# A change to a kernel

A Trainium2 kernel in Tile. Each change is traced through the code before it is run; then its result is given, and at the end why.

## The inputs

From the reference program:

~~~python
D_MODEL = 1024
BATCH = 1
SEQ = 512
DEPTH = 1
ATTN_HEADS = 8
ATTN_HEAD_DIM = 64
ATTN_WIDTH = ATTN_HEADS * ATTN_HEAD_DIM
KV_RANK = 256
IDX_HEADS = 8
IDX_DIM = 64
TOPK_MAX = 256
ATTN_QBLOCK = 64
N_BUCKETS = 32
MAX_DISTANCE = 128
SSM_HEADS = 16
SSM_HEAD_DIM = 64
SSM_INNER = SSM_HEADS * SSM_HEAD_DIM
SSM_GROUPS = 2
SSM_STATE = 128
CONV_WIDTH = 4
CONV_CH = SSM_INNER + 2 * SSM_GROUPS * SSM_STATE
SSD_CHUNK = 128
N_EXPERTS = 32
TOP_K = 4
D_EXPERT = D_MODEL
SWIGLU_LIMIT = 7.0
SWIGLU_ALPHA = 1.702
MOE_BLOCK = 128
EPS = 1e-6
SPLIT_SIZES = (ATTN_WIDTH, KV_RANK, IDX_HEADS * IDX_DIM, IDX_DIM, IDX_HEADS, SSM_INNER, CONV_CH, SSM_HEADS, 2 * D_MODEL)
D_IN = sum(SPLIT_SIZES)
DEPTH_2 = 2
N_MIXERS = 2
RMS_EPS = 1e-6
LN_EPS = 1e-5
CHUNK = 128
A_WIDTH = 2 * D_MODEL
A_GROUPS = 8
A_GROUP_DIM = A_WIDTH // A_GROUPS
B_WIDTH = 3 * D_MODEL // 2
B_HEADS = 12
B_HEAD_DIM = B_WIDTH // B_HEADS
RG_C = 8.0
N_A_LAYERS = (DEPTH_2 + 1) // 2
N_B_LAYERS = DEPTH_2 // 2
def setup_inputs(seed=0):
    out = dict(first_inputs(seed))
    for name, value in second_inputs(seed + 1).items():
        if name != "x":
            out[name + "_2"] = value
    return out
def setup_inputs(seed=0):
    import zlib
    import numpy as np
    out = dict(_drawn_inputs(seed))
    spreads = {}
    factors = {'rel_bias': 2.952,
     'kv_norm': 8.0,
     'q_norm': 8.0,
     'k_norm': 8.0,
     'idx_k_ln_w': 8.0,
     'idx_k_ln_b': 8.0,
     'conv_b': 5.358,
     'd_skip': 19.211,
     'ssm_norm': 3.635,
     'b_router': 4.434,
     'b_gu': 8.0,
     'b_dn': 8.0,
     'a_ln_w_2': 4.409,
     'a_ln_b_2': 25.623,
     'a_b_s_2': 3.338,
     'b_gate_a_b_2': 64.0,
     'b_gate_x_b_2': 31.614}
    for name, (base, spread) in spreads.items():
        noise = np.random.default_rng([zlib.crc32(name.encode()), seed]).standard_normal(out[name].shape)
        drawn = base * np.exp(spread * noise) if base else spread * noise
        out[name] = __import__('jax').numpy.asarray(drawn.astype(out[name].dtype))
    for name, factor in factors.items():
        out[name] = (out[name] * factor).astype(out[name].dtype)
    return out
~~~

## The kernel

This version passes the check below. Parts that the changes do not touch are left out, as marked.

~~~python
import math
from contextlib import ExitStack, contextmanager
import numpy as np
import concourse.bass as bass
import concourse.tile as tile
from concourse import mybir
from concourse._compat import with_exitstack
F32 = mybir.dt.float32
F32R = mybir.dt.float32r
I32 = mybir.dt.int32
U32 = mybir.dt.uint32
AF = mybir.ActivationFunctionType
OP = mybir.AluOpType
AX = mybir.AxisListType
P = 128
D = 1024
S = 512
NT = 4
KD = 8
NE = 32
NEG = -1.0e30
MARK = -(2.0 ** 126)
FILL = -(1.5 * 2.0 ** 127)
# ... lines 24 to 30 stand in the diff
    large = 16 + (np.log(nf / np.float32(16)) / np.float32(math.log(8.0)) * np.float32(16)).astype(np.int32)
    large = np.minimum(large, 31)
    return np.where(n < 16, n, large)
def constants():
    i = np.arange(P)
    parts = {}
    parts["ident"] = np.eye(P)
# ... lines 38 to 60 left out
def moe_constants():
    i = np.arange(P)
    parts = {}
    parts["iota128"] = np.broadcast_to(i, (P, P))
# ... lines 65 to 70 left out
def rank_constants():
# ... lines 72 to 74 left out
    parts["half"] = i[:, None] // 64
    parts["rows"] = np.where(i[:, None] // 64 == np.arange(2), i[:, None] % 32, -1)
# ... lines 77 to 80 left out
    parts["cap"] = np.broadcast_to(np.where(np.arange(NE) < NBIG, P, P // 2), (P, NE))
    return packed(parts)
def packed(parts):
    off, cols = {}, []
    n = 0
    for k, v in parts.items():
        v = np.asarray(v, np.float32).reshape(P, -1)
        off[k] = (n, v.shape[1])
        cols.append(v)
# ... lines 90 to 107 left out
def column_groups(kinds):
    n = {"c": 0, "g": 0}
    order = []
    for k in kinds:
        order.append((k, n[k]))
# ... lines 113 to 127 left out
def layout(a):
# ... lines 129 to 164 left out
    o["w_router"] = a["w_router"][0].reshape(KD, P, NE).transpose(1, 0, 2).reshape(P, KD * NE)
    off, cols, n = {}, [], 0
    for k, v in prm.items():
        v = np.asarray(v).reshape(P, -1)
        off[k] = (n, v.shape[1])
        cols.append(v)
        n += v.shape[1]
    o["prm"] = np.ascontiguousarray(np.concatenate(cols, 1))
    tok = lambda w: groups(w, 512).reshape(-1, P, w.shape[0] // 512, 2048).transpose(0, 2, 1, 3).reshape(-1, P, 2048)
    w = a["a_w_in_2"][0]
    o["wv"] = tok(w[:, 2048:4096])
    o["wug"] = np.stack([groups(w[:, :2048], 256), groups(w[:, 4096:], 256)], 1).reshape(16, P, 2048)
    o["wa_out"] = tok(a["a_w_out_2"][0])
    o["wxg"] = groups(a["b_w_in_2"][0], 256)
    o["wb_out"] = tok(a["b_w_out_2"][0])
    gw = np.stack([a["b_gate_a_w_2"][0], a["b_gate_x_w_2"][0]], 1)
    o["wgate"] = gw.reshape(3, 4, 2, P, P).transpose(0, 3, 1, 2, 4).reshape(3, P, 1024)
    o["ws"] = a["a_w_s_2"][0].transpose(2, 0, 1).reshape(P, 1024)
# ... lines 183 to 210 left out
class Kern:
    def __init__(self, ctx, tc, I, off, out, dbg=None, upto="end"):
        self.ctx, self.tc, self.nc, self.I, self.off, self.out = ctx, tc, tc.nc, I, off, out
        self.dbg, self.upto = dbg or {}, upto
        self.sb = ctx.enter_context(tc.tile_pool(name="sb", bufs=1))
        self.ps = ctx.enter_context(tc.tile_pool(name="ps", bufs=4, space=bass.MemoryType.PSUM))
        self.dr = ctx.enter_context(tc.tile_pool(name="dr", bufs=1, space=bass.MemoryType.DRAM))
# ... lines 218 to 226 left out
    def t(self, shape, tag, bufs=1, dt=F32):
        self.cnt += 1
        return self.sb.tile(shape, dt, tag=tag, bufs=bufs, name=f"{tag}_{self.cnt}")
    def pt(self, shape, tag, bufs=1, dt=F32):
        self.cnt += 1
        return self.cur.tile(shape, dt, tag=tag, bufs=bufs, name=f"{tag}_{self.cnt}")
# ... lines 233 to 241 left out
    def inorder(self, on=True):
# ... lines 243 to 245 left out
        last = None
        for i in traced[start:] if on else ():
            if i.engine == mybir.EngineType.DVE:
                if last is not None:
                    self.tc.add_manual_dep(i, last.name, mybir.DependencyInfo(mybir.DependencyClass.NoSync, mybir.DependencyReason.DATA), reason="in order")
                last = i
# ... lines 252 to 255 left out
    def small(self, shape, dt=F32, bufs=2):
# ... lines 257 to 260 left out
    def bank(self, tag="at", shape=(P, 512), dt=F32):
        self.cnt += 1
        return self.ps.tile(list(shape), dt, tag=tag, bufs=4, name=f"{tag}_{self.cnt}")
    def c(self, name):
        if name in COFF:
            o, n = COFF[name]
            return self.cst[:, o:o + n]
        o, n = COFF1[name]
        return self.cst1[:, o:o + n]
# ... lines 270 to 276 left out
        raw = self.t([P, 2048], tag, bufs)
        self.nc.sync.dma_start(raw[:, :n], ap)
        return raw
    def split(self, raw, n=2048, c0=0, pool=False):
        nc = self.nc
        hs, ls = [], []
        for a in range(0, n, 1024):
            m = min(1024, n - a)
            self.nsplit += 1
            if self.nsplit % 4 or not self.hl2:
                h = self.t([P, 1024], "H", 3, F32R)
                l = self.t([P, 1024], "L", 3, F32R)
            else:
                h, l = self.spared([P, 1024], "H2"), self.spared([P, 1024], "L2")
            src = raw[:, c0 + a:c0 + a + m]
            nc.scalar.copy(h[:, :m], src)
            eng = nc.gpsimd if pool and a < 1024 * pool or self.poolmod and self.nsplit % self.poolmod == 0 else nc.vector
            eng.tensor_tensor(l[:, :m], src, h[:, :m].bitcast(F32), op=OP.subtract)
            hs.append(h)
            ls.append(l)
        def f(col, width):
            b, o = divmod(col, 1024)
            return hs[b][:, o:o + width], ls[b][:, o:o + width]
        return f
# ... lines 301 to 309 left out
    def hl(self, dst_h, dst_l, src):
        h = self.nc.scalar.copy(dst_h, src)
        self.nc.vector.tensor_tensor(dst_l, src, dst_h.bitcast(F32), op=OP.subtract)
# ... lines 313 to 315 left out
        shape = list(v.shape)
# ... lines 317 to 319 left out
        nc.vector.tensor_scalar(i, v.bitcast(I32), 1, None, op0=OP.arith_shift_right)
# ... lines 321 to 330 left out
        for step in (self.start, self.mixer, self.moe, self.second):
# ... lines 332 to 335 left out
        nc, I = self.nc, self.I
# ... lines 337 to 354 left out
    def X(self, t, sl=slice(0, D)):
        return self.Xa[t // 2].rearrange("p a b -> p (a b)")[:, (t % 2) * D + sl.start:(t % 2) * D + sl.stop]
    def w4(self, dt=F32, shape=(P, 1024)):
        return self.t(list(shape), "w4", 4, dt)
    def w2(self, dt=F32, shape=(P, 512)):
        return self.t(list(shape), "w2", 6, dt)
    def mixer(self):
        nc, I, c, p = self.nc, self.I, self.c, self.p
# ... lines 363 to 368 left out
        def ht(k, sl=slice(0, S)):
# ... lines 370 to 375 left out
        small = self.bank()
# ... lines 377 to 424 left out
                    nc.tensor.transpose(b[:, j * P:(j + 1) * P], xn[:, (4 * g + j) * P:(4 * g + j + 1) * P], c("ident"))
# ... lines 426 to 465 left out
        nc, I, c, p = self.nc, self.I, self.c, self.p
# ... lines 467 to 471 left out
            nc.tensor.transpose(b[:, t * 88:(t + 1) * 88], sT[:88, t * P:(t + 1) * P], c("ident")[:88, :88])
# ... lines 473 to 476 left out
        nc.vector.tensor_reduce(mean, ki, axis=AX.X, op=OP.add)
# ... lines 478 to 483 left out
        nc.vector.tensor_reduce(var, sq, axis=AX.X, op=OP.add)
# ... lines 485 to 490 left out
            nc.tensor.transpose(b[:, t * P:(t + 1) * P], kc[:, t], c("ident"))
# ... lines 492 to 557 left out
        nc, I, c, p = self.nc, self.I, self.c, self.p
# ... lines 559 to 576 left out
        nc.scalar.dma_start(brs, bass.AP(tensor=brd.tensor, offset=brd.offset, ap=[[0, P], [384, 8], [1, 384]]))
        T = self.xu(shape=(P, 8, 256))
        nc.scalar.dma_start(T, bass.AP(tensor=brs.tensor, offset=brs.offset + 127, ap=[[8 * 384 - 1, P], [384, 8], [1, 256]]))
# ... lines 580 to 586 left out
        def kvt(k, sl=slice(0, S)):
# ... lines 588 to 624 left out
    def qknorm(self, sqq, sqk, sqkv, xhd):
# ... lines 626 to 646 left out
            nc.tensor.transpose(b[:48, t * P:(t + 1) * P], r48[:, t], c("ident"))
        rows = self.w2(F32R)
# ... lines 649 to 710 left out
                nc.tensor.transpose(pb[:, k * P:(k + 1) * P], lg[:, k * P:(k + 1) * P], c("ident"))
# ... lines 712 to 736 left out
    def ssm(self):
        nc, I, c, p = self.nc, self.I, self.c, self.p
# ... lines 739 to 747 left out
        gate = self.dr.tile([12, P, 2, S], F32, name="gate")
# ... lines 749 to 822 left out
            nc.tensor.transpose(b[:2, t * P:(t + 1) * P], r2[:, t], c("ident"))
        rows = self.w2()
# ... lines 825 to 882 left out
        self.hd = self.dr.tile([S, D], F32, name="hd")
# ... lines 884 to 893 left out
        def half(n, t):
            sl = slice(n * 512, (n + 1) * 512)
            x = self.X(t, sl)
            sq = self.w2()
            nc.scalar.activation(sq, x, AF.Square, accum_out=ssq[:, n, t:t + 1])
            b = self.bank()
            for j in range(4):
                nc.tensor.transpose(b[:, j * P:(j + 1) * P], x[:, j * P:(j + 1) * P], c("ident"))
            nc.gpsimd.tensor_tensor(xa[t][:, sl], x, A2[:, sl], op=OP.mult)
            xt = self.w2()
            nc.scalar.copy(xt, b)
            b = self.bank()
            for j in range(4):
                nc.tensor.matmul(b[:, :NE], lhsT=xt[:, j * P:(j + 1) * P], rhs=wra[:, 4 * n + j], start=j == 0, stop=j == 3)
            if n == 0:
                nc.vector.tensor_copy(lg0[:, t], b[:, :NE])
            else:
                b1.append(b)
# ... lines 912 to 972 left out
        (eng or self.nc.sync).dma_start(dst, bass.AP(tensor=row.tensor, offset=row.offset, ap=[[0, P], [1, D]]))
# ... lines 974 to 977 left out
    def steps(self):
        nc, c, p, sm = self.nc, self.c, self.p, self.sm
        N = 64
        x = self.small([P, NT, 16])
        nc.vector.tensor_tensor(x, sm[:, :, 72:88], p("dt_bias")[:, None, :].to_broadcast([P, NT, 16]), op=OP.add)
        x = x.rearrange("p t h -> p (t h)")
        dt = self.pt([P, N], "dt")
        self.softplus(dt, x, 1.0)
        na = self.small([P, 16])
        nc.scalar.activation(na, p("a_log"), AF.Exp)
        dA = self.pt([P, N], "dA")
        nc.vector.scalar_tensor_tensor(dA.rearrange("p (t h) -> p t h", t=NT), dt.rearrange("p (t h) -> p t h", t=NT), -1.0,
                                       na[:, None, :].to_broadcast([P, NT, 16]), op0=OP.mult, op1=OP.mult)
        for _ in range(3):
            yield
        b = self.bank()
        nc.tensor.matmul(b[:, :N], lhsT=c("tri"), rhs=dA, start=True, stop=True)
        ac = self.pt([P, N], "ac")
        nc.vector.tensor_copy(ac, b[:, :N])
        yield
        b = self.bank()
        nc.tensor.transpose(b[:N, :P], ac, c("ident"))
        act = self.w2()
        nc.scalar.copy(act[:N, :P], b[:N, :P])
        acd = self.dr.tile([N, P], F32, name="acd")
        nc.scalar.dma_start(acd, act[:N, :P])
        self.dt, self.ac, self.acd = dt, ac, acd
        yield
    def ssd(self):
        nc, c, p, BC, xs = self.nc, self.c, self.p, self.BC, self.xs
        dt, ac, acd = self.dt, self.ac, self.acd
        rows = {}
# ... lines 1010 to 1029 left out
                    nc.tensor.transpose(b[:, j * P:(j + 1) * P], xs[g][:, j, cs], c("ident"))
# ... lines 1031 to 1069 left out
        def post(ch):
# ... lines 1071 to 1073 left out
            for g in range(2):
                nc.tensor.transpose(b[:, g * P:(g + 1) * P], BC[:, g, cs], c("ident"))
            bt = self.pt([P, 2, P], "bt")
            nc.scalar.copy(bt, b[:, :256].rearrange("p (g i) -> p g i", g=2))
# ... lines 1078 to 1080 left out
            nc.gpsimd.tensor_tensor(xdt, xdt, dec[:, :, None].to_broadcast([P, 16, 64]), op=OP.mult)
            if ch:
# ... lines 1083 to 1085 left out
                nc.gpsimd.tensor_tensor(s3, s3, ea[:, :, None].to_broadcast([P, 16, 64]), op=OP.mult)
# ... lines 1087 to 1109 left out
    def softplus(self, out, x, sign):
        nc = self.nc
        sh = list(x.shape)
# ... lines 1113 to 1126 left out
    def modrest(self):
        nc, I, c = self.nc, self.I, self.c
        self.mrow = self.dr.tile([4, D], F32, name="mrow")
        self.mcol = self.pt([P, 2, KD], "mcol")
        for i in range(4):
            acc = self.pt([P, D], "macc")
            nc.gpsimd.memset(acc, 0.0)
            c0 = i * D
            nc.scalar.dma_start(acc[:1], I["b_ada"][None, 2 * D + c0:2 * D + c0 + D])
            yield
            for kk in range(4):
                raw = self.t([P, 2048], "raw", 4)
                nc.sync.dma_start(raw.rearrange("p (k n) -> p k n", k=2), I["w_ada"][kk * 256:(kk + 1) * 256, c0:c0 + D].rearrange("(k p) n -> p k n", p=P))
                for k in range(2):
                    nc.vector.scalar_tensor_tensor(acc, raw[:, k * D:(k + 1) * D], self.cond[:, 2 * kk + k:2 * kk + k + 1], acc, op0=OP.mult, op1=OP.add)
                yield
            yield
            for h in range(2):
                sl = slice(h * 512, (h + 1) * 512)
# ... lines 1146 to 1161 left out
    def biases(self):
        nc = self.nc
        self.bsd = self.dr.tile([P, 1536], F32, name="bsd")
        for c0, n in ((0, 1024), (1024, 512)):
            b, h = self.w4(), self.w4(F32R)
            nc.sync.dma_start(b[:, :n], self.I["b_moe"][:, c0:c0 + n])
            yield
            nc.scalar.copy(h[:, :n], b[:, :n])
            nc.scalar.mul(b[:, :n], b[:, :n], self.mcc("odd"))
            nc.gpsimd.tensor_scalar(h[:, :n], h[:, :n].bitcast(F32), self.mcc("sign"), None, op0=OP.mult)
            nc.gpsimd.tensor_tensor(b[:, :n], h[:, :n].bitcast(F32), b[:, :n], op=OP.add)
            nc.gpsimd.dma_start(self.bsd[:, c0:c0 + n], b[:, :n])
            yield
    def places(self):
# ... lines 1176 to 1182 left out
        for k in range(4):
            nc.vector.tensor_tensor(es[k], self.mcc("iota128")[:, None, :NE].to_broadcast([P, NT, NE]), xf[:, :, k:k + 1].to_broadcast([P, NT, NE]), op=OP.is_equal)
# ... lines 1185 to 1198 left out
        nc.vector.tensor_reduce(m4[:, 0], m.rearrange("p t e -> p e t"), axis=AX.X, op=OP.add)
        nc.vector.tensor_copy(m4[:, 1:], m4[:, :1].to_broadcast([P, NT - 1, NE]))
# ... lines 1201 to 1203 left out
    def ranks(self):
# ... lines 1205 to 1207 left out
        nc.vector.scalar_tensor_tensor(kr, self.cb[:, :NE], 64.0, self.mcc("keyrow"), op0=OP.mult, op1=OP.add)
        nc.vector.tensor_copy(cc[:, :1], self.cb[:, NE:NE + 1])
        nc.vector.scalar_tensor_tensor(cc[:, 1:2], cc[:, :1], 64.0, self.mcc("keycol"), op0=OP.mult, op1=OP.add)
        nc.vector.tensor_scalar(kr, kr, cc[:, 1:2], None, op0=OP.is_gt)
        nc.vector.tensor_reduce(cc[:, 2:], kr, axis=AX.X, op=OP.add)
        nc.vector.tensor_tensor(cc[:, 2:], cc[:, 2:], self.mcc("off32"), op=OP.add)
        self.perm = self.pt([P, P], "perm")
        nc.vector.tensor_scalar(self.perm, self.mcc("iota128"), cc[:, 2:], None, op0=OP.is_equal)
        self.cc = cc
    def ranked(self, src, dst):
        nc = self.nc
        b = self.bank()
        nc.tensor.transpose(b[:, :P], src.rearrange("p t e -> p (t e)"), self.c("ident"))
        st = self.pt([P, P], "srcT")
        nc.scalar.copy(st, b[:, :P])
# ... lines 1223 to 1225 left out
    def experts(self):
        nc = self.nc
        b = self.bank()
        nc.tensor.matmul(b[:, :NE], lhsT=self.mcc("mod32").to_broadcast([P, P]), rhs=self.perm[:, :NE], start=True, stop=True)
        nc.tensor.matmul(b[:, NE:2 * NE], lhsT=self.cc[:, :1].to_broadcast([P, P]), rhs=self.perm[:, :NE], start=True, stop=True)
        self.eid = self.pt([P, NE], "eid")
        nc.vector.tensor_copy(self.eid, b[:, :NE])
        self.eidi = self.pt([P, NE], "eidi", 1, I32)
        nc.vector.tensor_copy(self.eidi, self.eid)
        self.over = self.pt([P, NE], "over")
        nc.vector.tensor_tensor(self.over, b[:, NE:2 * NE], self.mcc("cap"), op=OP.subtract)
    def gates(self):
        nc, m8 = self.nc, self.m8
        ge = self.small([P, NT, 4])
        nc.vector.tensor_tensor(ge, m8[:, :, :4], m8[:, :, :1].to_broadcast([P, NT, 4]), op=OP.subtract)
        nc.scalar.activation(ge, ge, AF.Exp)
        gs = self.small([P, NT])
        nc.vector.tensor_reduce(gs, ge, axis=AX.X, op=OP.add)
        gr = self.small([P, NT])
        nc.vector.reciprocal(gr, gs)
        nc.vector.tensor_tensor(ge, ge, gr[:, :, None].to_broadcast([P, NT, 4]), op=OP.mult)
        es = [self.es[:, i] for i in range(4)]
        G = self.rt[:, 0]
        gb = lambda k: ge[:, :, k:k + 1].to_broadcast([P, NT, NE])
# ... lines 1250 to 1252 left out
            nc.vector.tensor_tensor(G, G, es[k], op=OP.add)
    def route(self):
        nc = self.nc
        G, m = self.rt[:, 2], self.rt[:, 3]
# ... lines 1257 to 1262 stand in the diff
        nc.vector.tensor_tensor(self.meta[:, :, :, 0], m, self.mcc("tok1")[:, :, None].to_broadcast([P, NT, NE]), op=OP.mult)
        nc.vector.tensor_copy(self.meta[:, :, :, 1], G)
        nc.vector.tensor_tensor(self.meta[:, :, :, 2], G, self.meta[:, :, :, 1].bitcast(F32), op=OP.subtract)
        nc.vector.tensor_copy(self.meta[:, :, :, 3], m)
# ... lines 1267 to 1271 left out
        nc.vector.tensor_reduce(nf, nb, axis=AX.X, op=OP.add)
        ni = self.pt([P, 1], "ovm", 1, I32)
# ... lines 1274 to 1276 left out
    def rows(self, oh):
        nc = self.nc
        hl = self.spared([P, 2, 1024], "hl")
        for g in range(2):
            b = self.bank()
            for j in range(4):
                k = 4 * g + j
                for t in range(NT):
                    nc.tensor.matmul(b[:, j * P:(j + 1) * P], lhsT=self.xa[t][:, k * P:(k + 1) * P], rhs=oh[:, t].bitcast(F32), start=t == 0, stop=t == NT - 1)
# ... lines 1286 to 1296 stand in the diff
        hl = self.spared([P, 2, 1024], "hl")
        for g in range(2):
            b = self.bank()
            for j in range(4):
                k = 4 * g + j
                nc.tensor.transpose(b[:, j * P:(j + 1) * P], src[:, k * P:(k + 1) * P], self.c("ident"))
            sl = slice(g * 512, (g + 1) * 512)
            self.hl(hl[:, 0, sl], hl[:, 1, sl], b)
# ... lines 1305 to 1315 stand in the diff
        return mc[:, o:o + n]
    def slots(self, dst, oh, meta):
        nc = self.nc
        s0, n = dst
        b = self.bank()
        for e in range(n):
            for t in range(NT):
                nc.tensor.matmul(b[:, 4 * e:4 * e + 4], lhsT=oh[e][:, t], rhs=meta[:, t, s0 + e], start=t == 0, stop=t == NT - 1)
# ... lines 1324 to 1326 left out
    def slot_row(self, ms, n):
        nc = self.nc
        u = self.small([P, n])
        nc.vector.tensor_scalar(u, ms[:, :, 0], 0.0, BIG, op0=OP.is_equal, op1=OP.mult)
        nc.vector.scalar_tensor_tensor(u, u, -1.0, ms[:, :, 0], op0=OP.add, op1=OP.add)
        return u
    def onehot(self, r, oh, pos=None, small=False):
        pos = self.pos if pos is None else pos
        return self.nc.vector.tensor_tensor(oh, self.mcc("iota64" if small else "iota128")[:, None, :].to_broadcast([P, NT, P]),
                                            pos[:, :, r:r + 1].to_broadcast([P, NT, P]), op=OP.is_equal)
# ... lines 1337 to 1346 stand in the diff
        nc = self.nc
        bs = [self.bank("mm") for _ in range(4)]
        for k, c0, w, n in pieces:
            w = self.split(w(), n, pool=k in pool)
            x = (hl[:, 0, k * P:(k + 1) * P], hl[:, 1, k * P:(k + 1) * P])
            for i in range(c0 // 512, (c0 + n) // 512):
                self.mm3(bs[i], x, w(i * 512 - c0, 512), k == 0, False)
                if k == KD - 1:
                    nc.tensor.matmul(bs[i], lhsT=sel[:, i // 2], rhs=self.bgu[:, (i % 2) * 512:(i % 2 + 1) * 512], start=False, stop=True)
            self.tick(1)
        return bs
# ... lines 1358 to 1372 stand in the diff
        g, u, s = self.w2(), self.w2(), self.w2()
        nc.vector.tensor_scalar(g, gb, 7.0, None, op0=OP.min)
        nc.scalar.activation(s, g, AF.Sigmoid, scale=1.702)
        nc.vector.tensor_scalar(u, ub, 7.0, -7.0, op0=OP.min, op1=OP.max)
# ... lines 1377 to 1389 stand in the diff
                    nc.tensor.matmul(b[64 * i:64 * i + 64], lhsT=x[:, j, 64 * h:64 * h + 64], rhs=w[:, k % 2 * D + i * 512:k % 2 * D + (i + 1) * 512], start=False, stop=k == KD - 1)
# ... lines 1391 to 1416 stand in the diff
        for n in range(2):
            sl = slice(n * 512, (n + 1) * 512)
            nc.vector.scalar_tensor_tensor(o[:, sl], bs[n], gate, gf[:, sl], op0=OP.mult, op1=OP.mult)
        return o
    def scatter(self, o, tok, small=False):
# ... lines 1422 to 1431 stand in the diff
        for t in range(NT):
            nc.vector.tensor_scalar(rel[:, t:t + 1], tok, float(t * P), None, op0=OP.subtract)
        oh = self.w2(F32R, (P, NT, P))
# ... lines 1435 to 1448 stand in the diff
        raw = self.raw()
        dst = raw if len(ap.shape) == 2 else raw.rearrange("p (k n) -> p k n", k=ap.shape[1])
        d = self.nc.sync.dma_start(dst, ap)
        if self.ahead is None:
            self.tc.keep_in_program_order(d)
        return raw
# ... lines 1455 to 1458 left out
    def moe_start(self):
        nc, I, c = self.nc, self.I, self.c
        self.nraw = 0
        self.phase("moe")
        self.ahead = None
        ahead = [self.wraw(I["w_gu"][0, k * P:(k + 1) * P, :]) for k in range(3)]
        self.spare = {"hl": [self.pt([P, 2, 1024], "hl", 3, F32R)]}
# ... lines 1466 to 1471 stand in the diff
        self.poolmod = 0
        self.spare.update({"H2": [self.pt([P, 1024], "H2", 1, F32R)], "L2": [self.pt([P, 1024], "L2", 1, F32R)]})
        bias = self.pt([P, 1536], "bias", 1, F32R)
        self.bgu, self.bdn = bias[:, :1024], bias[:, 1024:]
        raw = self.pt([P, 2, 1024], "hl", 3, F32R).bitcast(F32).rearrange("p k n -> p (k n)")
        self.tc.keep_in_program_order(nc.sync.dma_start(raw[:, :1536], self.bsd))
        nc.scalar.copy(bias, raw[:, :1536])
        self.ahead = ahead + [self.wraw(I["w_gu"][0, k * P:(k + 1) * P, :]) for k in range(3, KD)]
    def moe(self):
        nc, I, c, p = self.nc, self.I, self.c, self.p
        sel = self.sel0
        oh = self.oh0
        with self.tc.issue_after(self.first.ins):
            hl = self.rows(oh)
# ... lines 1486 to 1492 left out
        def fetch(i):
            r = TURNS[i]
            oh = self.w2(F32R, (P, NT, P))
            self.onehot(r, oh, small=r >= NBIG)
# ... lines 1497 to 1503 stand in the diff
                yield
                self.slot(0, oh)
                fetch(1)
                yield
# ... lines 1508 to 1510 left out
                yield
        def weights(i):
            g, d = I["w_gu"][0], I["w_dn"][0]
            if i:
# ... lines 1515 to 1528 stand in the diff
            else:
                with ExitStack() if i else self.tc.issue_after(self.first.ins):
                    bs = self.up(hl, sel, [(k, 0, lambda k=k: self.wraw(wg(k)), 2 * D) for k in range(KD)], (1, 3, 5) if i else ())
            if i == 0:
                self.rowload(self.gf, self.mrow[3], nc.gpsimd)
                for h in range(2):
                    row = self.mrow[3]
# ... lines 1536 to 1562 stand in the diff
                r = self.rstd(self.ssq, 0, 2)
                xn = [self.scaled(0, r[:, :1], self.nrow)]
                self.second_start()
            for n in range(2):
                x = self.X(t, slice(n * 512, (n + 1) * 512))
                pin(nc.vector.tensor_tensor(x, x, bs[n], op=OP.add))
            if t == NT - 1:
                self.units = self.hunits()
                h = self.normed(0, xn[0], *self.units[:2])
                xn.append(self.scaled(1, r[:, 1:2], self.nrow))
# ... lines 1573 to 1584 left out
    def overflow(self, gf):
        nc, I, tc = self.nc, self.I, self.tc
        nb, tmp = self.nblocks, self.pt([P, NE], "ovt")
        n = nc.values_load(self.nover[:1, :1], min_val=0, max_val=31)
        with tc.For_i(0, n, 1) as i:
# ... lines 1590 to 1594 left out
            nc.vector.tensor_scalar(tmp, cb, self.mcc("iotap"), None, op0=OP.is_le)
            nc.vector.tensor_reduce(tb[:, :1], tmp, axis=AX.X, op=OP.add)
            nc.vector.tensor_tensor(tmp, tmp, nb, op=OP.mult)
            nc.vector.tensor_reduce(tb[:, 1:2], tmp, axis=AX.X, op=OP.add)
            nc.vector.tensor_tensor(tb[:, 1:2], self.mcc("iotap"), tb[:, 1:2], op=OP.subtract)
            for src, dst in ((self.mcc("cap"), None), (self.eid, tb[:, 2:])):
                nc.vector.tensor_scalar(tmp, self.mcc("iota128")[:, :NE], tb[:, :1], None, op0=OP.is_equal)
                nc.vector.tensor_tensor(tmp, tmp, src, op=OP.mult)
                red = self.pt([P, 1], "ovcap") if dst is None else dst
                nc.vector.tensor_reduce(red, tmp, axis=AX.X, op=OP.add)
                if dst is None:
                    nc.vector.scalar_tensor_tensor(tb[:, 1:2], tb[:, 1:2], float(P), red, op0=OP.mult, op1=OP.add)
            ti = self.pt([P, 1], "ovi", 1, I32)
            nc.vector.tensor_copy(ti, tb[:, 2:])
            tbd = self.dr.tile([P, 3], F32, name="tbd")
            tid = self.dr.tile([P, 1], I32, name="tid")
# ... lines 1611 to 1613 left out
            r = tbd[bass.ds(i, 1), :]
            nc.sync.dma_start(row, bass.AP(tensor=r.tensor, offset=r.offset, ap=[[0, P], [1, 3]]))
            ei = self.pt([1, 1], "ove", 1, I32)
            nc.sync.dma_start(ei, tid[bass.ds(i, 1), :])
            ev = nc.sync.value_load(ei[:1, :1], min_val=0, max_val=NE - 1)
            se = self.pt([P, NE], "ovse")
            nc.vector.tensor_scalar(se, self.mcc("iota128")[:, :NE], row[:, :1], None, op0=OP.is_equal)
            big = self.pt([P, NT, NE], "ovbig")
            col = self.pt([P, NT], "ovcol")
            meta = self.pt([P, NT, 1, 4], "ovmeta", 1, F32R)
            sb = se[:, None, :].to_broadcast([P, NT, NE])
            for q in range(4):
                src = self.pos if q == 0 else self.meta[:, :, :, q - 1].bitcast(F32)
                nc.vector.tensor_tensor(big, src, sb, op=OP.mult)
                if q == 0:
                    nc.vector.tensor_reduce(col, big, axis=AX.X, op=OP.add)
                else:
                    red = self.pt([P, NT], "ovred")
                    nc.vector.tensor_reduce(red, big, axis=AX.X, op=OP.add)
# ... lines 1633 to 1636 left out
            oh = self.w2(F32R, (P, NT, P))
            for t in range(NT):
                nc.vector.tensor_scalar(oh[:, t], self.mcc("iota128"), col[:, t:t + 1], None, op0=OP.is_equal)
            u, ms = self.slots((0, 1), [oh], meta)
            gate = self.pt([P, 1], "ovg")
            nc.vector.tensor_tensor(gate, ms[:, :, 1], ms[:, :, 2], op=OP.add)
            sel = self.select(row[:, 2:])
            gi = self.pt([P, 1], "ovgi", 1, I32)
            nc.vector.tensor_copy(gi, u)
            hl = self.transposed(self.gather(gi))
            wg = I["w_gu"][bass.ds(ev, 1)].rearrange("o k n -> (o k) n")
            wd = I["w_dn"][bass.ds(ev, 1)].rearrange("o k n -> (o k) n")
            def piece(ap):
                w = self.pt([P, 2, 1024], "hl", 3, F32R).bitcast(F32)
# ... lines 1651 to 1658 stand in the diff
                    nc.vector.tensor_tensor(x, x, bs[n], op=OP.add)
    def square(self, n, t, ssq):
        sq = self.w2()
        self.nc.scalar.activation(sq, self.X(t, slice(n * 512, (n + 1) * 512)), AF.Square, accum_out=ssq[:, n, t:t + 1])
    def rstd(self, ssq, t, n=1):
# ... lines 1664 to 1666 left out
        nc.vector.tensor_scalar(v, v, 1.0 / D, 1e-6, op0=OP.mult, op1=OP.add)
# ... lines 1668 to 1670 left out
    def hunits(self):
        H = [self.unit(F32R), self.unit(F32R)]
        L = [self.unit(F32R), self.unit(F32R)]
        def ht(k, sl=slice(0, S)):
            return H[k // 4][:, k % 4, sl], L[k // 4][:, k % 4, sl]
        return H, L, ht
    def scaled(self, t, r, row):
        xn = self.w4()
        self.nc.vector.scalar_tensor_tensor(xn, self.X(t), r, row, op0=OP.mult, op1=OP.mult)
        return xn
    def normed(self, t, xn, H, L):
        nc = self.nc
        for g in range(2):
            b = self.bank()
            for j in range(4):
                k = 4 * g + j
                nc.tensor.transpose(b[:, j * P:(j + 1) * P], xn[:, k * P:(k + 1) * P], self.c("ident"))
            sl = slice(t * P, (t + 1) * P)
            h = self.hl(H[g][:, :, sl], L[g][:, :, sl], b.rearrange("p (j t) -> p j t", j=4))
        return h
    def fm(self, ap, ht, nk=KD, tick=0.0):
        w = self.wload(ap)
        bs = [self.bank("mm"), self.bank("mm")]
# ... lines 1694 to 1698 left out
    def halves(self, aps, ht, each):
        ws = [self.wload(ap) for ap in aps]
        bs = [[self.bank("mm"), self.bank("mm")] for _ in aps]
        for i in range(2):
            sl = slice(i * 256, (i + 1) * 256)
            for w, b in zip(ws, bs):
                for k in range(KD):
                    if i == 0 and (b is bs[0] and k == 0 or b is bs[1] and k == 4):
                        each(b is bs[1])
                    for f in range(2):
                        self.mm3(b[f][:, sl], w(k * 256 + f * P, P), ht(k, sl), k == 0, k == KD - 1)
        return bs
    def tm(self, aps, lhs, before=None, after=None):
        bs = [self.bank("mm") for _ in range(NT)]
        n = len(aps)
        def mm(w, kk, j, t):
            self.mm3(bs[t], lhs(4 * kk + j, slice(t * P, (t + 1) * P)), w(j * 512, 512), kk == 0 and j == 0, kk == n - 1 and j == 3)
        if before:
            ws = [self.split(self.load(ap), pool=2) for ap in aps]
            for t in range(NT):
                before(t)
                for kk in range(n):
                    for j in range(4):
                        mm(ws[kk], kk, j, t)
            return bs
        m = n - 2 if after else n
        for kk in range(m):
            w = self.wload(aps[kk])
            for j in range(4):
                for t in range(NT):
                    mm(w, kk, j, t)
        if after:
            ws = [self.wload(ap) for ap in aps[m:]]
            for t in range(NT):
                for kk in range(m, n):
                    for j in range(4):
                        mm(ws[kk - m], kk, j, t)
                after(t, bs[t])
        return bs
    def pair(self, u):
        h, l = self.unit(F32R), self.unit(F32R)
        for j in range(4):
            self.hl(h[:, j], l[:, j], u[:, j])
# ... lines 1742 to 1748 left out
    def second(self):
        nc, I, c = self.nc, self.I, self.c
# ... lines 1751 to 1765 left out
        for n in range(4):
# ... lines 1767 to 1769 left out
            if n == 0:
                ws, sx = self.spatial()
        nm = self.pt([P, NT], "vmean")
        nc.vector.tensor_reduce(nm, sm, axis=AX.X, op=OP.add)
# ... lines 1774 to 1779 left out
        nc.vector.tensor_reduce(var, sm, axis=AX.X, op=OP.add)
# ... lines 1781 to 1786 left out
        for g in range(8):
            ub = self.fm(I["wug"][2 * g], ht)
            us = []
            for b in ub:
                u = self.w2()
                nc.scalar.activation(u, b, AF.Gelu_apprx_tanh)
                us.append(u)
            gb = self.fm(I["wug"][2 * g + 1], ht)
            for f, b in enumerate(gb):
                k = 2 * g + f
                if k % 4 == 0:
                    yu.append(self.unit())
# ... lines 1799 to 1802 left out
                nc.gpsimd.tensor_tensor(us[f], us[f], th, op=OP.mult)
                sb = self.bank()
                for t in range(NT):
                    nc.tensor.matmul(sb[:, t * P:(t + 1) * P], lhsT=vu[k // 4][:, t, (k % 4) * P:(k % 4 + 1) * P], rhs=ws[:, k // 2], start=True, stop=True)
                nc.vector.scalar_tensor_tensor(y.rearrange("p (t i) -> p t i", t=NT), sb.rearrange("p (t i) -> p t i", t=NT), p("a_ln_w")[:, k:k + 1],
                                               sx[:, k, None, :].to_broadcast([P, NT, P]), op0=OP.mult, op1=OP.add)
                nc.vector.scalar_tensor_tensor(y, y, 0.5, us[f], op0=OP.mult, op1=OP.mult)
# ... lines 1810 to 1813 left out
        def residual(n, norm):
            def after(t, b):
                x = self.X(t, slice(n * 512, (n + 1) * 512))
# ... lines 1817 to 1822 left out
        def turned(t):
            if t != 2:
                t0, m = (2, 2) if t == 3 else (t, 1)
                r = self.rstd(ssq, t0, m)
                xn.extend(self.scaled(t0 + i, r[:, i:i + 1], nrow) for i in range(m))
            if t in (1, 2):
                self.normed(t - 1, xn[t - 1], H, L)
        for n in range(2):
            self.tm([I["wa_out"][4 * n + kk] for kk in range(4)], lhs, after=residual(n, turned))
# ... lines 1832 to 1841 left out
        us, hs = {}, []
# ... lines 1843 to 1852 left out
        def gates(q, j):
# ... lines 1854 to 1858 left out
            ah, al = self.w2(F32R), self.w2(F32R)
# ... lines 1860 to 1916 left out
        def last(t):
# ... lines 1918 to 1925 left out
    def spatial(self):
        nc, I, c = self.nc, self.I, self.c
        ws = self.pt([P, 8, P], "ws")
# ... lines 1929 to 1939 left out
        sx = self.unit(shape=(P, 16, P))
# ... lines 1941 to 1952 left out
        nc, I = self.nc, self.I
# ... lines 1954 to 1966 left out
    I = {}
    for name, a in arrays.items():
        I[name] = nc.dram_tensor(f"in_{name}_dram", list(a.shape), mybir.dt.from_np(a.dtype), kind="ExternalInput").ap()
# ... lines 1970 to 1974 left out
~~~

## The check

Each version is built for the chip and then run in the instruction-level simulator with its race detector on. The run must end, and the outputs must be finite and agree with the reference within bounds. A version can fail by a data race, a semaphore race, a deadlock, NaN or inf, wrong values, a read of memory that it has not written, or a refusal by the build. The simulator fills memory that was never written with NaN and refuses most reads of bytes that still belong to an earlier tile. Tile gives a tile its slot at its first write; tiles of one tag take their slots in the order in which the code first writes them, while other ready work may be reordered; a deadlock over slots is found when the kernel is built. The race detector takes semaphore waits and drains, with what follows from them, as order. Queue order serves between TensorE's matmuls and transposes, except in the row-tile case below; on another engine it does not order a compute instruction's write after an earlier compute instruction's read, whatever the distance. It also counts as data races, when nothing orders them, two engines on one PSUM bank and 32-partition quadrant, reads included; two matmuls from different row tiles of one tiling mode into one bank and quadrant; and two Pool instructions in which different Q7 cores both read or both write the same 16 partitions, the cores being counted from each operand's start partition. A wait on an engine's compute instruction covers its earlier compute instructions. Most reads of SBUF or PSUM bytes last written under another tensor's name are refused, padding included.

## Change 1, to the kernel above

~~~diff
--- before.py
+++ after.py
@@ -24,7 +24,14 @@
 BIG = float(2 ** 20)
 NBIG = 17
 NRAW = 5
-TURNS = [0] + [r for i in range(NE - NBIG) for r in (NBIG + i, 1 + i)] + list(range(NE - NBIG + 1, NBIG))
+def turns():
+    lead = max(1, 2 * NBIG - NE + 1)
+    out, big = list(range(lead)), list(range(lead, NBIG))
+    for r in range(NBIG, NE):
+        out += [r] + big[:1]
+        big = big[1:]
+    return out
+TURNS = turns()
 def t5_bucket(dist):
     n = np.maximum(dist, 0)
     nf = np.maximum(n, 1).astype(np.float32)
@@ -1257,6 +1264,7 @@
         self.ranked(self.rt[:, 0], G)
         self.meta = self.pt([P, NT, NE, 4], "meta", 1, F32R)
         self.gidx = self.pt([P, NE], "gidx", 1, I32)
+        self.sidx = self.pt([P, NE], "sidx", 1, I32)
         self.gate = self.pt([P, NE], "gate")
         self.last = self.pt([P, 1], "last")
         nc.vector.tensor_scalar(m, self.pos, BIG / 2, None, op0=OP.is_lt)
@@ -1286,11 +1294,10 @@
             sl = slice(g * 512, (g + 1) * 512)
             self.hl(hl[:, 0, sl], hl[:, 1, sl], b)
         return hl
-    def gather(self, gidx, small=False):
+    def gather(self, gidx):
         x = self.w4()
-        o, src = (x[:, :512], self.hd.rearrange("s (h n) -> (s h) n", h=2)) if small else (x, self.hd)
-        self.nc.gpsimd.indirect_dma_start(out=o[:, :], out_offset=None, in_=src[:, :],
-                                          in_offset=bass.IndirectOffsetOnAxis(ap=gidx, axis=0), bounds_check=(2 * S if small else S) - 1, oob_is_err=False)
+        self.nc.gpsimd.indirect_dma_start(out=x[:gidx.shape[0], :], out_offset=None, in_=self.hd[:, :],
+                                          in_offset=bass.IndirectOffsetOnAxis(ap=gidx, axis=0), bounds_check=S - 1, oob_is_err=False)
         return x
     def transposed(self, src):
         nc = self.nc
@@ -1305,11 +1312,20 @@
         return hl
     def turned(self, src):
         nc = self.nc
-        x = self.pt([P, 4, P], "sx", 3)
+        x = self.pt([P, 4, P], "sx", 2)
         b = self.bank()
         for j in range(4):
-            nc.tensor.transpose(b[:, j * P:(j + 1) * P], src[:, j * P:(j + 1) * P], self.c("ident"))
+            c0 = j // 2 * 256 + j % 2
+            nc.tensor.transpose(b[:, j * P:(j + 1) * P], src[:, c0:c0 + 255:2], self.c("ident"))
         nc.scalar.copy(x, b.rearrange("p (j s) -> p j s", j=4))
+        return x
+    def turned64(self, src):
+        nc = self.nc
+        x = self.pt([P, 8, 64], "sx", 2)
+        b = self.bank()
+        for k in range(KD):
+            nc.tensor.transpose(b[:, k * 64:(k + 1) * 64], src[:64, k * P:(k + 1) * P], self.c("ident")[:64, :64])
+        nc.scalar.copy(x, b.rearrange("p (k s) -> p k s", k=KD))
         return x
     def mcc(self, name):
         mc, (o, n) = (self.mc, MCOFF[name]) if name in MCOFF else (self.rc, RCOFF[name])
@@ -1337,10 +1353,9 @@
     def slot(self, r, oh, small=False):
         u, ms = self.slots((r, 1), [oh], self.meta)
         nc = self.nc
+        nc.vector.tensor_copy(self.gidx[:, r:r + 1], u)
         if small:
-            nc.vector.tensor_scalar(self.gidx[:, r:r + 1], u, 2.0, self.mcc("half"), op0=OP.mult, op1=OP.add)
-        else:
-            nc.vector.tensor_copy(self.gidx[:, r:r + 1], u)
+            nc.vector.tensor_scalar(self.sidx[:, r:r + 1], u, 2.0, self.mcc("half"), op0=OP.mult, op1=OP.add)
         nc.vector.tensor_tensor(self.gate[:, r:r + 1], ms[:, :, 1], ms[:, :, 2], op=OP.add)
         return u
     def up(self, hl, sel, pieces, pool=(1, 3, 5)):
@@ -1358,15 +1373,14 @@
     def up64(self, x, sel, wg):
         nc = self.nc
         bs = [self.bank("mm") for _ in range(2)]
+        for b in range(2):
+            for h in range(2):
+                nc.tensor.matmul(bs[b], lhsT=self.half(sel, b, h), rhs=self.bgu[:, h * 512:(h + 1) * 512], start=h == 0, stop=False)
         for k in range(KD):
             w = self.wraw(wg(k))
-            h, j = divmod(k, 4)
             for i in range(4):
-                nc.tensor.matmul(bs[i // 2][64 * (i % 2):64 * (i % 2) + 64], lhsT=x[:, j, 64 * h:64 * h + 64], rhs=w[:, i * 512:(i + 1) * 512], start=k == 0, stop=False)
+                nc.tensor.matmul(bs[i // 2][64 * (i % 2):64 * (i % 2) + 64], lhsT=x[:, k], rhs=w[:, i * 512:(i + 1) * 512], start=False, stop=k == KD - 1)
             self.tick(1)
-        for i in range(4):
-            nc.tensor.matmul(bs[i // 2][64 * (i % 2):64 * (i % 2) + 64], lhsT=sel[:, i // 2, :64].bitcast(F32),
-                             rhs=self.bgu[:, (i % 2) * 512:(i % 2 + 1) * 512].bitcast(F32), start=False, stop=True)
         return bs
     def glu(self, gb, ub):
         nc = self.nc
@@ -1377,13 +1391,13 @@
         nc.gpsimd.tensor_tensor(s, s, g, op=OP.mult)
         nc.vector.scalar_tensor_tensor(u, u, 1.0, s, op0=OP.add, op1=OP.mult)
         return u
-    def down64(self, x, sel, wd, gate):
+    def down64(self, x, sel, ws, gate):
         nc = self.nc
         b = self.bank()
-        for i in range(2):
-            nc.tensor.matmul(b[64 * i:64 * i + 64], lhsT=sel[:, i, :64].bitcast(F32), rhs=self.bdn.bitcast(F32), start=True, stop=False)
+        for h in range(2):
+            nc.tensor.matmul(b, lhsT=self.half(sel, h, h), rhs=self.bdn, start=h == 0, stop=False)
         for kk in range(4):
-            w = self.wraw(wd(kk))
+            w = ws(kk)
             for k in (2 * kk, 2 * kk + 1):
                 h, j = divmod(k, 4)
                 for i in range(2):
@@ -1391,26 +1405,26 @@
         o = self.w2()
         nc.vector.scalar_tensor_tensor(o, b, gate, self.gf2, op0=OP.mult, op1=OP.mult)
         return o
-    def act(self, bs):
+    def acted(self, us):
         nc = self.nc
         hl = self.spared([P, 2, 1024], "hl")
-        for n in range(2):
-            u = self.glu(bs[n], bs[2 + n])
+        for n, u in enumerate(us):
             b = self.bank()
             for j in range(4):
-                nc.tensor.transpose(b[:, j * P:(j + 1) * P], u[:, j * P:(j + 1) * P], self.c("ident"))
+                c0 = j // 2 * 256 + j % 2
+                nc.tensor.transpose(b[:, j * P:(j + 1) * P], u[:, c0:c0 + 255:2], self.c("ident"))
             sl = slice(n * 512, (n + 1) * 512)
             self.hl(hl[:, 0, sl], hl[:, 1, sl], b)
         return hl
-    def down(self, hl, sel, pieces, gate, gf, pool=()):
+    def down(self, hl, sel, ws, gate, gf):
         nc = self.nc
         bs = [self.bank() for _ in range(2)]
         for n in range(2):
             nc.tensor.matmul(bs[n], lhsT=sel[:, n], rhs=self.bdn, start=True, stop=False)
-        for k0, w, m in pieces:
-            w = self.split(w(), m * D, pool=k0 // 2 in pool)
-            for j in range(m):
-                k = k0 + j
+        for kk in range(4):
+            w = ws(kk)
+            for j in range(2):
+                k = 2 * kk + j
                 for n in range(2):
                     self.mm3(bs[n], (hl[:, 0, k * P:(k + 1) * P], hl[:, 1, k * P:(k + 1) * P]), w(j * D + n * 512, 512), False, k == KD - 1)
         o = self.w4()
@@ -1422,10 +1436,10 @@
         dst = self.yd.rearrange("s (h n) -> (s h) n", h=2) if small else self.yd
         self.nc.gpsimd.indirect_dma_start(out=dst[:, :], out_offset=bass.IndirectOffsetOnAxis(ap=tok, axis=0), in_=o[:, :], in_offset=None,
                                           bounds_check=(2 * S if small else S) - 1, oob_is_err=False, compute_op=OP.add)
-    def combine(self, tok, o):
+    def combine(self, tok, o, small=False):
         nc = self.nc
         hl = self.spared([P, 2, 1024], "hl")
-        for n in range(2):
+        for n in range(1 if small else 2):
             sl = slice(n * 512, (n + 1) * 512)
             self.hl(hl[:, 0, sl], hl[:, 1, sl], o[:, sl])
         rel = self.small([P, NT])
@@ -1435,14 +1449,22 @@
         nc.vector.tensor_tensor(oh, self.mcc("iota128")[:, None, :].to_broadcast([P, NT, P]), rel[:, :, None].to_broadcast([P, NT, P]), op=OP.is_equal)
         for t in range(NT):
             bs = [self.bank() for _ in range(2)]
-            for n in range(2):
-                for i in range(2):
-                    nc.tensor.matmul(bs[n], lhsT=oh[:, t], rhs=hl[:, i, n * 512:(n + 1) * 512], start=i == 0, stop=i == 1)
+            for i in range(2):
+                for n in range(2):
+                    p, sl = (slice(64 * n, 64 * n + 64), slice(0, 512)) if small else (slice(0, P), slice(n * 512, (n + 1) * 512))
+                    nc.tensor.matmul(bs[n], lhsT=oh[p, t], rhs=hl[p, i, sl], start=i == 0, stop=i == 1)
             yield bs
     def select(self, e):
-        sel = self.pt([P, 2, P], "sel", 3, F32R)
+        sel = self.pt([P, 2, P], "sel", 2, F32R)
         self.nc.vector.tensor_scalar(sel, self.mcc("rows")[:, :, None].to_broadcast([P, 2, P]), e, None, op0=OP.is_equal)
         return sel
+    def select64(self, e):
+        sel = self.sel64.pop(0)
+        self.sel64.append(sel)
+        self.nc.vector.tensor_scalar(sel[:, 64:].rearrange("p (b c) -> p b c", b=2)[:, :, :64], self.mcc("rows")[:, :, None].to_broadcast([P, 2, 64]), e, None, op0=OP.is_equal)
+        return sel
+    def half(self, sel, b, h):
+        return sel[:, b * P + (1 - h) * 64:b * P + (1 - h) * 64 + P]
     def wraw(self, ap):
         if self.ahead:
             return self.ahead.pop(0)
@@ -1466,6 +1488,10 @@
         self.rc = self.pt([P, RCARR.shape[1]], "rc")
         nc.scalar.dma_start(self.rc, I["rcst"])
         self.sel0 = self.select(0.0)
+        self.sel64 = [self.pt([P, 320], f"selz{i}", 1, F32R) for i in range(2)]
+        for z in self.sel64:
+            for c0, n in ((0, P), (P, P), (2 * P, 64)):
+                nc.vector.tensor_scalar(z[:, c0:c0 + n], self.mcc("iota128")[:, :n], -1.0, None, op0=OP.is_equal)
         self.pos = self.pt([P, NT, NE], "rpos")
         self.gf, self.gf2 = self.pt([P, D], "gf"), self.pt([P, 512], "gf2")
         self.hl2 = 3
@@ -1497,7 +1523,7 @@
             u = self.slot(r, oh, r >= NBIG)
             if i == NE - 1:
                 nc.vector.tensor_copy(self.last, u)
-            out[i] = self.gather(self.gidx[:, r:r + 1], r >= NBIG)
+            out[i] = self.gather(self.gidx[:64 if r >= NBIG else P, r:r + 1])
         def following(i):
             if i == 0:
                 self.route()
@@ -1515,14 +1541,14 @@
                 r = TURNS[i]
                 ev = nc.sync.value_load(self.eidi[:1, r:r + 1], min_val=0, max_val=NE - 1)
                 g, d = (I[n][bass.ds(ev, 1)].rearrange("o k n -> (o k) n") for n in ("w_gu", "w_dn"))
-            return lambda k: g[k * P:(k + 1) * P], lambda kk: d[kk * 256:(kk + 1) * 256].rearrange("(k p) n -> p k n", p=P)
+            return lambda k: g[k * P:(k + 1) * P], lambda kk: d[kk * 256:(kk + 1) * 256].rearrange("(p k) n -> p (k n)", k=2)
         self.bg = []
-        prev = None
+        prev = []
         for i, r in enumerate(TURNS):
             small = r >= NBIG
             wg, wd = weights(i)
             if i:
-                sel = self.select(self.eid[:, r:r + 1])
+                sel = (self.select64 if small else self.select)(self.eid[:, r:r + 1])
             self.bg = [following(i)]
             if small:
                 bs = self.up64(hl, sel, wg)
@@ -1536,27 +1562,38 @@
                     nc.gpsimd.dma_start(self.gf2[64 * h:64 * h + 64], bass.AP(tensor=row.tensor, offset=row.offset + 512 * h, ap=[[0, 64], [1, 512]]))
             self.drain()
             if i + 1 < NE:
-                hl = (self.turned if TURNS[i + 1] >= NBIG else self.transposed)(out.pop(i + 1))
-            if prev:
-                prev()
-            if small:
-                ah = self.turned(self.glu(*bs))
-            else:
-                ah = self.act(bs)
-            def prev(r=r, small=small, ah=ah, sel=sel, wd=wd, pool=()):
+                hl = (self.turned64 if TURNS[i + 1] >= NBIG else self.transposed)(out.pop(i + 1))
+            for step in prev[:1]:
+                step()
+            us = [self.glu(*bs)] if small else [self.glu(bs[n], bs[2 + n]) for n in range(2)]
+            for step in prev[1:]:
+                step()
+            ah = self.turned(us[0]) if small else self.acted(us)
+            def steps(r=r, small=small, ah=ah, sel=sel, wd=wd):
                 gate = self.gate[:, r:r + 1]
-                o = self.down64(ah, sel, wd, gate) if small else self.down(ah, sel, [(2 * kk, lambda kk=kk: self.wraw(wd(kk)), 2) for kk in range(4)], gate, self.gf, pool)
-                if r == TURNS[-1]:
-                    return o
-                self.scatter(o, self.gidx[:, r:r + 1], small)
-        o = prev(pool=(0, 1))
+                got = {}
+                def piece(kk):
+                    if kk not in got:
+                        w = self.wraw(wd(kk))
+                        got[kk] = w if small else self.split(w)
+                    return got.pop(kk)
+                def begin():
+                    got[0] = piece(0)
+                def end():
+                    o = self.down64(ah, sel, piece, gate) if small else self.down(ah, sel, piece, gate, self.gf)
+                    if r == TURNS[-1]:
+                        return o
+                    self.scatter(o, (self.sidx if small else self.gidx)[:, r:r + 1], small)
+                return begin, end
+            prev = steps()
+        o = prev[1]()
         row = self.t([P, 2048], "raw", 4)
         self.nrow, self.ssq = row[:, :D], row[:, D:D + 2 * NT].rearrange("p (n t) -> p n t", n=2)
         self.loadx(self.yd)
         self.rowload(self.nrow, I["norm_w"][0])
         self.overflow(self.gf)
         pin = self.tc.keep_in_program_order
-        for t, bs in enumerate(self.combine(self.last, o)):
+        for t, bs in enumerate(self.combine(self.last, o, TURNS[-1] >= NBIG)):
             if t == NT - 1:
                 self.hl2 = 1
                 self.poolmod = 8
@@ -1651,8 +1688,8 @@
                 nc.sync.dma_start(w.rearrange("p k n -> p (k n)") if len(ap.shape) == 2 else w, ap)
                 return w.rearrange("p k n -> p (k n)")
             bs = self.up(hl, sel, [(k, 0, lambda k=k: piece(wg[k * P:(k + 1) * P]), 2 * D) for k in range(KD)])
-            ah = self.act(bs)
-            o = self.down(ah, sel, [(2 * kk, lambda kk=kk: piece(wd[kk * 256:(kk + 1) * 256].rearrange("(k p) n -> p k n", p=P)), 2) for kk in range(4)], gate, gf)
+            ah = self.acted([self.glu(bs[n], bs[2 + n]) for n in range(2)])
+            o = self.down(ah, sel, lambda kk: self.split(piece(wd[kk * 256:(kk + 1) * 256].rearrange("(p k) n -> p (k n)", k=2))), gate, gf)
             for t, bs in enumerate(self.combine(u, o)):
                 for n in range(2):
                     x = self.X(t, slice(n * 512, (n + 1) * 512))
~~~

### Trace

1. Hunks in order.
- `TURNS`: new order from `turns()`.
- New `sidx` [P, NE] I32.
- `gather`: always full rows, into `x[:64]` or `x[:128]`.
- `turned`/`acted`: stride-2 transpose columns; tag "sx" goes from 3 bufs to 2; new `turned64`.
- `slot`: `gidx` = u always, `sidx` = 2u+half for small turns.
- `up64`/`down64`: bias matmuls come first, over 128 partitions, through `half`.
- `down`: takes `ws(kk)`.
- `combine`: small path with `oh[p, t]`, `hl[p, i, sl]` on partition halves.
- `select`: "sel" goes from 3 bufs to 2; new `select64`, `half`, two `selz` tiles [P, 320].
- Main loop: `begin`/`end` steps around `glu`; `w_dn` is loaded as "(p k) n".
- `overflow`: same calls adapted.

2. TURNS. lead = max(1, 34−32+1) = 3, out = [0,1,2], big = 3..16 (14 entries). r = 17..30 each pair with 3..16, and r = 31 stands alone. The total is 3+28+1 = 32. The last turn is 31, small, so `combine(..., True)` runs.

3. Does the new `w_dn` layout match the transposes? With "(p k) n -> p (k n)", partition p, block j of piece kk holds row 256kk+2p+j. In `acted`, bank n, block j reads columns c0+2p with c0 = (j//2)·256 + j%2. The slice `c0:c0+255:2` has 128 elements, and for c0 = 257 it ends at 511. Block k = 4n+j therefore holds feature 512n+256(j//2)+2p+j%2. For k = 5: 512+2p+1, and `down` uses kk = 2, j = 1: 512+2p+1. For k = 7: 768+2p+1 on both sides. In `down64`, `h, j = divmod(k, 4)` picks `x[:, j, 64h:64h+64]`, feature 512h+256(j//2)+2p+j%2, against `w[:, k % 2 * D ...]` of piece k//2. The rows agree.

4. Small input. The gather fills `x[:64]` with all 1024 columns. `turned64` reads only `src[:64, ...]`, writes `b[:, k*64:(k+1)*64]` for k = 0..7 (all 512 columns), and `up64` takes `x[:, k]` [128, 64] against `wg(k)`. Partitions 64..127 of the gathered tile are never read. Rows skipped by `bounds_check` depend on the handling of empty slots in `slot_row`.

5. `selz` contents. The initial `is_equal` with −1.0 on an iota writes zeros over 0..127, 128..255 and 256..319. `select64` writes `sel[:, 64:]` viewed as (2, 128), first 64 of each: columns 64..127 (b=0) and 192..255 (b=1). `half(sel, b, h)` starts at 128b+64(1−h): (0,0) is 64..191, selector then zeros; (0,1) is 0..127, zeros then selector; (1,0) is 192..319; (1,1) is 128..255. All stay inside 320, and the selector lands on output partitions 64h..64h+63. In `up64`, bank b gets bias half h on partition half h with selector b, as the removed `sel[:, i // 2]`, `i % 2` did. `down64` uses `half(sel, h, h)`, equal to the old `sel[:, i]` on partitions 64i.

6. Accumulation bits. `start=h == 0` covers all 128 partitions and 512 columns of the bank; every later matmul has `start=False`. The Trainium skill, page "PSUM — Partial Sum Buffer", states that a matmul write sets the written-bits on the quadrants it writes and that a matmul without the first flag adds where bits are set. The 64-partition matmuls thus add onto the bias. All use the full 128 rows, so no row tiles share a bank here.

7. Rotation of `sel64`. Small turns sit at i = 3, 5, …, 29, 31. Turn 3 takes selz0, and its `end` runs in iteration 4. Turn 5 takes selz1, turn 7 rewrites selz0. Turns 29 and 31 have turn 30 (r = 16) between them. The rewrite comes after the last read in program order, on a VectorE write against TensorE reads, which Tile orders.

8. Tag "sel", 2 bufs. Tiles: sel0, sel1, sel2, then sel4, sel6, …. sel1 takes the second slot. sel2 is written at the top of iteration 2 and needs sel0's slot; sel0's last reader is `end` of turn 0 in iteration 1. sel4 needs sel1's slot, released in iteration 2. In the alternating part at most one is live at a new write. The overflow `select` follows turn 30's `end`.

9. Tag "sx", 2 bufs, both shapes 2 KiB per partition. Iteration 2 writes x3 (`turned64`). Iteration 3: `up64` reads x3, `turned` writes ah3. Iteration 4: `turned64` writes x5 into x3's slot, already released, then `end` reads ah3. Iteration 5: ah5 takes ah3's slot. Iteration 30 writes x31 while ah29 is live, two slots; ah31 takes ah29's. No write waits on a later reader.

10. Tag "hl", 3 bufs. Iteration 1: hl1 is consumed by `up`, hl2 is written while ah0 is live, `end` releases ah0, then ah1 is written. The peak is three names with hl1 already read.

11. `begin` holds one H/L split across `glu`. `got[0] = piece(0)`: `piece` stores, pops and returns; `end` calls `piece(0)`, finds it and pops it. `split(w)` at n = 2048 takes two H and two L tiles of three, plus the spare. `glu` uses only w2 tiles, so nothing between asks for H. In `down`, kk = 2's split needs a slot freed by kk = 0's matmuls, which come earlier in the code. For the last turn `prev[1]()` runs without `begin`, and `piece(0)` loads it itself.

12. Tag w2, 6 bufs. A big turn's two `glu` calls write g,u,s twice, six tiles, while the next one-hot from `following` has been read by `slots` already. Then `down64` of the previous small turn asks for `o`, the seventh; it takes the slot of the first g, whose readers (Sigmoid, Pool multiply) precede it and wait on nothing later. The two u tiles stay live until `acted`, and only one new w2 tile lies between. The body of `w2` users at lines 1486–1510 is partly left out.

13. PSUM "at", 4 bufs: `transposed` takes two, `down` two, `acted` two, each evacuated in code order. "mm" banks are released by `glu` before the next `up`.

14. Small `combine`: do row tiles collide? n = 0 reads partitions 0..63 into `bs[0]`, n = 1 partitions 64..127 into `bs[1]`. The page cited in step 6 forbids different row tiles in one bank; these are two live tiles, hence two banks. Trips: t = 0 takes banks A,B, t = 1 C,D, t = 2 reuses two released ones. A reused bank is released by the VectorE add `tensor_tensor(x, x, bs[n])`, and the new matmul waits on that release, which follows the old matmuls. Base partitions of `oh[p, t]` and `hl[p, i, sl]` match at 0 or 64. Only `hl[:, :, 0:512]` is written and read. `self.last` holds u on both halves, since `iota64` one-hots feed `slots`; the old `2u+half` index relied on that and `sidx` keeps it. Output is token × column half n.

15. `sidx[:, r]` is written in `slot` before turn r's scatter. Space: selz adds 2560 B, "sx" frees 2048 B, "sel" frees 1024 B, `sidx` adds 128 B; net −384 B. The stride-2 transpose operand steps along the free dimension only, fp32.

16. No printed line leads to a failure. The riskiest new access is the 64-row matmul pair in `combine`, closed by `bs = [self.bank() for _ in range(2)]` with `bs[n]` per half. Next comes slot pressure on w2 and "sx", closed by steps 9 and 12. The forecast is a pass.

Verdict before the run: it passes the check (chance of passing: 70 in 100).

### Result

The version deadlocked.

~~~text
DeadlockException: Deadlock detected!
Tile w2_2954_13189 (needed by I-13119, BassTileLoopBlock from kernel.py::1626) is waiting for a slot of tag 'w2' of pool 'sb' (bufs=6); only 1 of that tag's slots is held (by w2_2935_13096), but this control-flow block can't start until as many are free as its body uses.
Tile raw_3140_13985 (needed by I-13986, InstDMACopy from kernel.py::285) is waiting for a slot of tag 'raw' of pool 'sb' (bufs=4); all of that tag's slots are held by raw_2936_13098, raw_3096_13698, raw_3101_13708, raw_3135_13927.
If the tiles on a line above must be live at the same time, raise bufs= for their tag or give some of them another tag.
  line 2008, in kernel: with tile.TileContext(nc) as tc:
~~~

## Trying a fix

The message's first line says that the overflow block waits for more free w2 slots than five, while `w2_2935_13096` holds one. Its number directly precedes `raw_2936_13098`, the tile made for `self.nrow`, so it is the `o = self.w2()` of the last `down64`. The new `turns()` ends in small turn 31. Before, the last turn was big and `down` returned a `w4` tile. `combine` reads `o` only after `self.overflow(self.gf)`, whose body writes a one-hot and twice g, u, s in w2: all six slots. The `raw` line is likely a consequence, since `raw_2936_13098` is among its holders and is kept past the loop. The result has to cross the loop outside w2. `w4` did so before; the printed body takes two of its four slots.

~~~diff
--- before.py
+++ after.py
@@ -1392,5 +1392,5 @@
         nc.vector.scalar_tensor_tensor(u, u, 1.0, s, op0=OP.add, op1=OP.mult)
         return u
-    def down64(self, x, sel, ws, gate):
+    def down64(self, x, sel, ws, gate, final=False):
         nc = self.nc
         b = self.bank()
@@ -1403,5 +1403,5 @@
                 for i in range(2):
                     nc.tensor.matmul(b[64 * i:64 * i + 64], lhsT=x[:, j, 64 * h:64 * h + 64], rhs=w[:, k % 2 * D + i * 512:k % 2 * D + (i + 1) * 512], start=False, stop=k == KD - 1)
-        o = self.w2()
+        o = self.w4(shape=(P, 512)) if final else self.w2()
         nc.vector.scalar_tensor_tensor(o, b, gate, self.gf2, op0=OP.mult, op1=OP.mult)
         return o
@@ -1581,5 +1581,5 @@
                     got[0] = piece(0)
                 def end():
-                    o = self.down64(ah, sel, piece, gate) if small else self.down(ah, sel, piece, gate, self.gf)
+                    o = self.down64(ah, sel, piece, gate, r == TURNS[-1]) if small else self.down(ah, sel, piece, gate, self.gf)
                     if r == TURNS[-1]:
                         return o
~~~

With the last result in `w4`, no w2 tile is live across the overflow block, so six slots can be free. One `w4` tile plus the body's gather and output makes three of four, as in the version before the change. The smaller shape adds no space. The main risk is a second fault in code that the deadlock kept from running, above all the 64-row float32r matmuls of the small `combine`. Chance of passing: 80 in 100.

The patched version passed the check.

The pass confirms that the last result's w2 slot kept the overflow block from starting, and that the `raw` line went with it; the patched version was not run on a chip. The patch cures the fault and keeps every part of the change. It gives up one `w4` slot across the loop, as the kernel before the change did. By the printed code, an order of `TURNS` that ends on a big turn should also keep w2 free at the loop, but no run tested it.

## Why change 1 failed

The rule comes from the message, taken for tiles first written in the body: a control-flow block cannot start until as many slots of a tag are free as its body uses. A tile written before the block and read after it takes one of them away, and here its reader also waits for the block, so the wait closes on itself.

Before the change the last turn was 16, a big turn, and `down` put `o` in `self.w4()`, which kept all six w2 slots free at the loop.

On a chip. The build stops while the instructions are being ordered, so no program exists and nothing reaches a chip.

The trace in hindsight. Step 2 found "The last turn is 31, small", but followed it only into `combine`, not into the tag of `o`.

Step 12 counted w2 within the turn loop alone and closed on "only one new w2 tile lies between". It did not ask when the last `o` is released: the lines `if r == TURNS[-1]: return o` skip the `scatter` that reads it on every other small turn.

Step 1 listed `overflow` as "same calls adapted", and apart from a line on `select` in step 8 no step counted the slots of its loop body. With the `oh` in `combine`, the printed body names eight w2 tiles for six slots.

Step 16's "closed by steps 9 and 12" is therefore false for w2, and so is "No printed line leads to a failure". The order in step 2, the indices in steps 3 and 5 and the −384 B in step 15 recount correctly.

To carry over. When a tile is written before a control-flow block such as a `tc.For_i` loop, read after it and not used in it, check that tile's tag: the slots left free at the block's entry must cover the slots that the body's own tiles use of that tag. Check it again when a change alters which branch produces the tile, or what the body uses.
